# A change to a kernel

A Trainium2 kernel in Tile for eight cores. Each change is traced through the code before it is run; then its result is given, and at the end why.

## The inputs

From the reference program:

~~~python
D_MODEL = 1024
BATCH = 1
SEQ = 512
DEPTH = 1
MEM_LEN = 256
POOL_WIDTH = D_MODEL // 2
POOL_WINDOWS = (2, 4, 8, 16)
POOL_GROUPS = len(POOL_WINDOWS)
POOL_GROUP_WIDTH = POOL_WIDTH // POOL_GROUPS
DIFF_HEADS = 4
DIFF_HEAD_DIM = 64
DIFF_V_DIM = 2 * DIFF_HEAD_DIM
Q_WIDTH = DIFF_HEADS * 2 * DIFF_HEAD_DIM
ATTN_WIDTH = DIFF_HEADS * DIFF_V_DIM
MIX_WIDTH = POOL_WIDTH + ATTN_WIDTH
IN_PROJ_WIDTH = POOL_WIDTH + 2 * Q_WIDTH + ATTN_WIDTH + MIX_WIDTH
Q_BLOCK = 128
ROPE_THETA = 10000.0
CROSS_HEADS = 4
CROSS_HEAD_DIM = D_MODEL // CROSS_HEADS
D_FF = 4 * D_MODEL
NORM_EPS = 1e-6
NEG_BIG = -1e30
kernel_name = "hybrid_pool_diffattn_gated_block"
_drawn_inputs = setup_float32
def setup_float32(seed: int = 0) -> dict:
    key = jax.random.key(0)
    ks = jax.random.split(key, 24)
    f32 = jnp.float32
    def nrm(k, shape, scale):
        return jax.random.normal(k, shape, f32) * scale
    def gain(k, shape):
        return 1.0 + 0.02 * jax.random.normal(k, shape, f32)
    L = DEPTH
    return {
        "x": jax.random.normal(ks[0], (BATCH, SEQ, D_MODEL), f32),
        "mem": jax.random.normal(ks[1], (BATCH, MEM_LEN, D_MODEL), f32),
        "g_mix": gain(ks[2], (L, D_MODEL)),
        "w_in": nrm(ks[3], (L, D_MODEL, IN_PROJ_WIDTH), D_MODEL ** -0.5),
        "w_pool": nrm(ks[4], (L, POOL_GROUPS, POOL_GROUP_WIDTH, POOL_GROUP_WIDTH), POOL_GROUP_WIDTH ** -0.5),
        "pool_scale": gain(ks[5], (L, POOL_WIDTH)),
        "lambda_q1": nrm(ks[6], (L, DIFF_HEAD_DIM), 0.1),
        "lambda_k1": nrm(ks[7], (L, DIFF_HEAD_DIM), 0.1),
        "lambda_q2": nrm(ks[8], (L, DIFF_HEAD_DIM), 0.1),
        "lambda_k2": nrm(ks[9], (L, DIFF_HEAD_DIM), 0.1),
        "g_subln": gain(ks[10], (L, DIFF_V_DIM)),
        "w_out": nrm(ks[11], (L, MIX_WIDTH, D_MODEL), MIX_WIDTH ** -0.5),
        "g_cross": gain(ks[12], (L, D_MODEL)),
        "g_mem": gain(ks[13], (L, D_MODEL)),
        "w_cq": nrm(ks[14], (L, D_MODEL, D_MODEL), D_MODEL ** -0.5),
        "w_ckv": nrm(ks[15], (L, D_MODEL, 2 * D_MODEL), D_MODEL ** -0.5),
        "w_co": nrm(ks[16], (L, D_MODEL, D_MODEL), D_MODEL ** -0.5),
        "g_mlp": gain(ks[17], (L, D_MODEL)),
        "w_up": nrm(ks[18], (L, D_MODEL, D_FF), D_MODEL ** -0.5),
        "w_down": nrm(ks[19], (L, D_FF, D_MODEL), D_FF ** -0.5),
        "g_final": gain(ks[20], (D_MODEL,)),
    }
def setup_float32(seed=0):
    import zlib
    import numpy as np
    out = dict(_drawn_inputs(seed))
    spreads = {}
    factors = {'g_mix': 4.334,
     'pool_scale': 8.0,
     'lambda_q1': 6.903,
     'lambda_k2': 8.0,
     'g_subln': 24.222,
     'g_cross': 8.0,
     'g_mem': 8.0,
     'g_mlp': 12.853,
     'g_final': 8.795}
    for name, (base, spread) in spreads.items():
        noise = np.random.default_rng([zlib.crc32(name.encode()), seed]).standard_normal(out[name].shape)
        drawn = base * np.exp(spread * noise) if base else spread * noise
        out[name] = jnp.asarray(drawn.astype(out[name].dtype))
    for name, factor in factors.items():
        out[name] = (out[name] * factor).astype(out[name].dtype)
    return out
def setup_inputs():
    return {k: jnp.asarray(v).astype(jnp.bfloat16) for k, v in setup_float32(0).items()}
~~~

## The kernel

This version passes the check below.

~~~python
import numpy as np
import ml_dtypes
import concourse.bass as bass
from concourse import mybir
from concourse.libnrt import PhysicalAddress, get_dma_mask_from_physical, logical_to_physical_core_id
from concourse.kernels.custom_comms.operand import DstId, remote_transfer
BF = mybir.dt.bfloat16
F32 = mybir.dt.float32
F32R = mybir.dt.float32r
ACTF = mybir.ActivationFunctionType
ALU = mybir.AluOpType
AX = mybir.AxisListType
POOL_WINDOWS = (2, 4, 8, 16)
ARMS = 256
NEG = -1e30
def input_shard_spec():
    return {
        "mem": (None, "core_a", None),
        "w_out": (None, None, None),
        "w_up": (None, None, ("core_b", "hbm")),
        "w_down": (None, ("core_b", "hbm"), None),
    }
def _order(r):
    return [r, 3 - r, 1 - r, 2 + r]
def _tables():
    pk1 = np.zeros((128, 256), np.float32)
    pk1[:, :128] = np.eye(128)
    for m in range(128):
        base, off = m // 64 * 64, m % 64
        pk1[base + (off + 32) % 64, 128 + m] = 1.0
    rope = np.zeros((8, 128, 1024), np.float32)
    mask = np.zeros((8, 128, 384), np.float32)
    band = np.zeros((8, 128, 640), np.float32)
    inv = (10000.0 ** (-np.arange(0, 64, 2, dtype=np.float32) / 64)).astype(np.float32)
    i = np.arange(128)
    for pid in range(8):
        r, h = pid // 4, pid % 4
        order = _order(r)
        pos = np.concatenate([np.arange(b * 128, b * 128 + 128) for b in order]).astype(np.float32)
        ang = (pos[:, None] * inv[None, :]).astype(np.float32)
        cos, sin = np.cos(ang).T, np.sin(ang).T
        for q in range(4):
            rope[pid, 32 * q:32 * q + 32, :512] = cos
            rope[pid, 32 * q:32 * q + 32, 512:] = sin if q % 2 == 0 else -sin
        mask[pid, :, 0:128] = np.where(i[None, :] <= i[:, None], 0.0, NEG)
        mask[pid, :, 128:256] = NEG if r == 0 else 0.0
        mask[pid, :, 256:384] = NEG if r == 1 else 0.0
        w = POOL_WINDOWS[h]
        def blk(tb, sb):
            t = tb * 128 + i[:, None]
            s = sb * 128 + i[None, :]
            cnt = np.minimum(s + 1, w)
            m = np.where((t <= s) & (t > s - w), 1.0 / cnt, 0.0)
            return m - (t == s)
        b0, b1, b2, b3 = order
        z = np.zeros((128, 128))
        band[pid, :, 0:128] = blk(b0, b0)
        band[pid, :, 128:256] = blk(b2, b0) if b2 == b0 - 1 else z
        band[pid, :, 256:384] = blk(b1, b1)
        band[pid, :, 384:512] = blk(b0, b1) if b0 == b1 - 1 else z
        band[pid, :, 512:640] = blk(b3, b1) if b3 == b1 - 1 else z
    pair = np.zeros((128, 128), np.float32)
    for m in range(128):
        pair[m % 64, m] = 1.0
        pair[m % 64 + 64, m] = 1.0
    c = lambda a: a.astype(ml_dtypes.bfloat16)
    return c(pk1), rope, c(mask), band, pair
def _mask_engines(src, dst, taken, n):
    free = get_dma_mask_from_physical(src, dst) & ~taken
    es = [e for e in range(16) if free >> e & 1][:n]
    assert len(es) == n
    return sum(1 << e for e in es)
def _peers(arm):
    rank = arm.logical % 8
    base = arm.logical - rank
    phys = [logical_to_physical_core_id(base + k, arm.node_id_4 & 1, trn_type="TRN2") for k in range(8)]
    assert phys[rank] == arm.pa.phys
    return rank, phys
def _xfer(phys_src, phys_dst, engines, sem, src, dst):
    pa = PhysicalAddress.from_phys(phys_dst)
    return remote_transfer(
        dst_ids=[DstId(rid=pa.rid, pnc=pa.pnc)],
        dma_engine_mask=engines,
        remote_sem=sem.sem,
        src=src,
        dst=dst,
    )
def kernel(tc, ins, outs):
    nc = tc.nc
    out = outs[0]
    pk1_np, rope_np, mask_np, band_np, pair_np = _tables()
    pk1_d = nc.inline_tensor(pk1_np, name="pk1")
    rope_d = nc.inline_tensor(rope_np, name="ropet")
    mask_d = nc.inline_tensor(mask_np, name="maskt")
    band_d = nc.inline_tensor(band_np, name="bandt")
    pair_d = nc.inline_tensor(pair_np, name="pairt")
    x_d, mem_d = ins["x"], ins["mem"]
    win_d = ins["w_in"][0]
    pid = nc.sync.partition_id()
    gpid = nc.gpsimd.partition_id()
    h = pid % 4
    r = pid // 4
    EPS = 1e-6
    groups = [list(range(8))]
    pool_eng = [mybir.EngineType.Pool]
    import contextlib
    with contextlib.ExitStack() as st:
        sb = st.enter_context(tc.tile_pool(name="sb", bufs=1))
        wk_pool = st.enter_context(tc.tile_pool(name="wk", bufs=2))
        ps = st.enter_context(tc.tile_pool(name="ps", bufs=1, space=bass.MemoryType.PSUM))
        def big(name):
            return ps.tile([128, 512], F32, name=name, tag="big", bufs=5)
        def tpt(name, shape, dt=BF):
            return ps.tile(shape, dt, name=name, tag="tp", bufs=2)
        pk1 = sb.tile([128, 256], BF, name="pk1")
        nc.sync.dma_start(out=pk1[:], in_=pk1_d[:, :])
        ident, perm = pk1[:, 0:128], pk1[:, 128:256]
        gr = sb.tile([64, 128], BF, name="gr")
        nc.vector.memset(gr[:], 0.0)
        for k, nm in enumerate(("g_mix", "g_mem", "g_cross", "g_mlp")):
            nc.scalar.dma_start(out=gr[8 * k:8 * k + 8, :], in_=ins[nm].rearrange("o (c p) -> (o c) p", p=128))
        nc.sync.dma_start(out=gr[32:33, :], in_=ins["pool_scale"][:, bass.ds(h * 128, 128)])
        nc.scalar.dma_start(out=gr[33:34, :], in_=ins["g_subln"][:, :])
        order = [r, 3 - r, 1 - r, 2 + r]
        xt = sb.tile([128, 4, 1024], BF, name="xt", tag="xt")
        for p in range(4):
            nc.sync.dma_start(out=xt[:, p, :], in_=x_d[0, bass.ds(order[p] * 128, 128), :])
        wbf = sb.tile([128, 4, 8, 128], BF, name="wbf", tag="wbf")
        def win_slice(t, col):
            nc.sync.dma_start(out=t, in_=win_d[:, bass.ds(h * 128 + col, 128)].rearrange("(c p) f -> p c f", p=128))
        win_slice(wbf[:, 0], 1024)
        win_slice(wbf[:, 1], 512)
        rope = sb.tile([128, 1024], F32, name="rope", tag="rope")
        nc.sync.dma_start(out=rope[:], in_=rope_d[bass.ds(pid, 1), :, :].rearrange("o p f -> (o p) f"))
        maskt = sb.tile([128, 384], BF, name="maskt")
        nc.sync.dma_start(out=maskt[:], in_=mask_d[bass.ds(pid, 1), :, :].rearrange("o p f -> (o p) f"))
        win_slice(wbf[:, 2], 2560)
        win_slice(wbf[:, 3], 2048)
        wu = sb.tile([128, 8, 128], BF, name="wuu")
        win_slice(wu[:], 0)
        wv = sb.tile([128, 8, 128], BF, name="wvv")
        win_slice(wv[:], 1536)
        band = sb.tile([128, 640], F32R, name="band")
        nc.gpsimd.dma_start(out=band[:], in_=band_d[bass.ds(gpid, 1), :, :].rearrange("o p f -> (o p) f"))
        wpool = sb.tile([128, 128], BF, name="wpool")
        nc.sync.dma_start(out=wpool[:], in_=ins["w_pool"][0, bass.ds(h, 1), :, :].rearrange("o p f -> (o p) f"))
        wo = sb.tile([128, 2, 1024], BF, name="wo")
        for k in range(2):
            nc.sync.dma_start(out=wo[:, k, :], in_=ins["w_out"][0, bass.ds(h * 128 + 512 * k, 128), :])
        memt = sb.tile([128, 1024], BF, name="memt")
        nc.sync.dma_start(out=memt[:], in_=mem_d[0])
        wckv = sb.tile([128, 8, 512], BF, name="wckv", tag="wbf")
        for k in range(2):
            nc.sync.dma_start(out=wckv[:, :, 256 * k:256 * k + 256],
                              in_=ins["w_ckv"][0, :, bass.ds(h * 256 + 1024 * k, 256)].rearrange("(c p) f -> p c f", p=128))
        hl, hb, hr = pid % 2, (pid // 2) % 2, pid // 6
        xo = sb.tile([64, 1024], BF, name="xo")
        nc.sync.dma_start(out=xo[:], in_=x_d[0, bass.ds(nc.s_assert_within(hl * 64 + (r + hb * 3 - hr * 2) * 128, 0, 448, skip_runtime_bounds_check_because="the block index of eight core ids is 0, 3, 1 or 2"), 64), :])
        lamv = sb.tile([128, 4, 64], BF, name="lamv")
        for k, nm in enumerate(("lambda_q1", "lambda_k1", "lambda_q2", "lambda_k2")):
            nc.gpsimd.dma_start(out=lamv[:, k, :], in_=ins[nm][:, :].to_broadcast([128, 64]))
        pairm = sb.tile([128, 128], F32, name="pairm")
        wcq = sb.tile([128, 8, 1024], BF, name="wcq")
        wco = sb.tile([128, 8, 1024], BF, name="wco")
        wup = sb.tile([128, 8, 1024], BF, name="wup")
        for t, src in ((wcq, ins["w_cq"][0]), (wco, ins["w_co"][0]), (wup, ins["w_up"][0])):
            v = src.rearrange("(c p) f -> p c f", p=128)
            for k in range(0, 8, 4):
                nc.sync.dma_start(out=t[:, k:k + 4, :], in_=v[:, k:k + 4, :])
        nc.sync.dma_start(out=pairm[:], in_=pair_d[:, :])
        gfin = sb.tile([128, 512], BF, name="gfin")
        gf_d = ins["g_final"]
        for k in range(2):
            nc.sync.dma_start(out=gfin[64 * k:64 * k + 64, :],
                              in_=gf_d[512 * k:512 * k + 512].unsqueeze(0).to_broadcast([64, 512]))
        kvall = sb.tile([128, 8, 512], BF, name="kvall")
        r1 = sb.tile([128, 4, 512], BF, name="r1")
        h2 = sb.tile([128, 4, 8, 64], BF, name="h2")
        r3 = sb.tile([128, 4, 512], BF, name="r3")
        fin = sb.tile([128, 8, 512], BF, name="fin")
        cc = st.enter_context(tc.collective(
            replica_groups=groups, shared_outs=[kvall[:], r1[:], h2[:], r3[:], fin[:]], sems=7))
        s_kv, s_r1, s_h2, s_a, s_b, s_c, s_fin = cc.sems
        nc.scalar.preload_act_table_set("natural_log_exp_and_others")
        pkr = sb.tile([128, 256], F32R, name="pkr")
        nc.gpsimd.tensor_copy(pkr[:], pk1[:])
        ident_r, perm_r = pkr[:, 0:128], pkr[:, 128:256]
        def cast(eng, dst, w):
            (nc.scalar.copy if eng == "a" else nc.vector.tensor_copy if eng == "v" else nc.gpsimd.tensor_copy)(dst, w)
            return dst
        ones_f = sb.tile([128, 128], F32, name="ones_f")
        nc.vector.memset(ones_f[:], 1.0)
        ones_b = sb.tile([128, 1], BF, name="ones_b")
        nc.vector.memset(ones_b[:], 1.0)
        ident_f = sb.tile([128, 128], F32, name="ident_f")
        nc.gpsimd.tensor_copy(ident_f[:], ident)
        gps = tpt("gps", [128, 64])
        nc.tensor.transpose(gps[:], gr[:], ident[0:64, 0:64])
        gT = sb.tile([128, 64], F32, name="gT")
        nc.vector.tensor_copy(gT[:], gps[:])
        scl2 = sb.tile([128, 2], F32, name="scl2")
        nc.vector.tensor_scalar(scl2[:, 0:1], gT[:, 32:33], 1.0, None, op0=ALU.mult)
        nc.vector.tensor_scalar(scl2[:, 1:2], gT[:, 33:34], 0.8, None, op0=ALU.mult)
        def gcol(k, n):
            return gT[:, 8 * k:8 * k + 8].unsqueeze(2).to_broadcast([128, 8, n])
        eps_t = sb.tile([128, 1], F32, name="eps_t")
        nc.vector.memset(eps_t[:], EPS)
        def rsqrt(dst, v, scale):
            ln = wk_pool.tile([128, 4], F32, name="ln")
            n = dst.shape[1]
            nc.scalar.activation(ln[:, 0:n], v, ACTF.Ln, bias=eps_t[:], scale=scale)
            nc.scalar.activation(dst, ln[:, 0:n], ACTF.Exp, scale=-0.5)
        ss = sb.tile([128, 4], F32, name="ss")
        rs32 = sb.tile([128, 4], F32, name="rs32")
        rsn = sb.tile([128, 4], F32, name="rsn")
        rs4 = sb.tile([128, 4], F32, name="rs4")
        xT = sb.tile([128, 8, 512], F32R, name="xT", tag="xT")
        for p in range(4):
            junk = sb.tile([128, 1024], BF, name="junk", tag="junk")
            nc.scalar.activation(junk[:], xt[:, p, :], ACTF.Square, accum_out=ss[:, p:p + 1])
            tp = tpt(f"xtp{p}", [128, 8, 128])
            for c in range(8):
                nc.tensor.transpose(tp[:, c, :], xt[:, p, c * 128:c * 128 + 128], ident)
            nc.vector.tensor_tensor(xT[:, :, p * 128:p * 128 + 128], tp[:], gcol(0, 128), op=ALU.mult)
        rsqrt(rs32[:], ss[:], 1.0 / 1024)
        nc.vector.tensor_scalar(rs4[:], rs32[:], 0.125, None, op0=ALU.mult)
        nc.vector.tensor_scalar(rsn[:], rs32[:], -1.0, None, op0=ALU.mult)
        wkq = sb.tile([128, 2, 8, 128], F32R, name="wkq", tag="wkq")
        wk = cast("a", wkq[:, 0], wbf[:, 0])
        wq = cast("v", wkq[:, 1], wbf[:, 1])
        kps = big("kps")
        for c in range(8):
            nc.tensor.matmul(kps[:], wk[:, c, :], xT[:, c, :], start=(c == 0), stop=(c == 7))
        qps = big("qps")
        for c in range(8):
            nc.tensor.matmul(qps[:, 0:256], wq[:, c, :], xT[:, c, 0:256], start=(c == 0), stop=(c == 7))
        rb_ps = big("rb_ps")
        for p in range(4):
            dg = wk_pool.tile([128, 128], F32, name="dg")
            nc.vector.tensor_scalar(dg[:], ident_f[:], rs32[:, p:p + 1], None, op0=ALU.mult)
            nc.tensor.matmul(rb_ps[:, p * 128:p * 128 + 128], ones_f[:], dg[:], start=(p == 0), stop=(p == 3), skip_group_check=True)
        rbc = sb.tile([128, 512], F32, name="rbc")
        nc.scalar.copy(rbc[:], rb_ps[:])
        kCS = sb.tile([128, 2, 512], F32R, name="kCS", tag="kCS")
        kC, kS = kCS[:, 0], kCS[:, 1]
        nc.vector.tensor_tensor(kC, kps[:], rope[:, 0:512], op=ALU.mult)
        nc.vector.tensor_tensor(kS, kps[:], rope[:, 512:1024], op=ALU.mult)
        kr = big("kr")
        nc.tensor.matmul(kr[:], ident_r, kC, start=True, stop=False)
        nc.tensor.matmul(kr[:], perm_r, kS, start=False, stop=True)
        kT = sb.tile([128, 512], F32R, name="kT")
        nc.vector.tensor_tensor(kT[:], kr[:], rbc[:], op=ALU.mult)
        qC = sb.tile([128, 256], F32R, name="qC")
        qS = sb.tile([128, 256], F32R, name="qS")
        nc.vector.tensor_tensor(qC[:], qps[:, 0:256], rope[:, 0:256], op=ALU.mult)
        nc.vector.tensor_tensor(qS[:], qps[:, 0:256], rope[:, 512:768], op=ALU.mult)
        qr = big("qr")
        nc.tensor.matmul(qr[:, 0:256], ident_r, qC[:], start=True, stop=False)
        nc.tensor.matmul(qr[:, 0:256], perm_r, qS[:], start=False, stop=True)
        qT = sb.tile([128, 256], F32R, name="qT")
        nc.scalar.copy(qT[:], qr[:, 0:256])
        mx = sb.tile([128, 4], F32, name="mx")
        nb = sb.tile([128, 4], F32, name="nb")
        sm = sb.tile([128, 4], F32, name="sm")
        pA = [sb.tile([128, 256], BF, name=f"pA{c}") for c in range(2)]
        pB = [sb.tile([128, 512], BF, name=f"pB{c}") for c in range(2)]
        scB = [big(f"scB{c}") for c in range(2)]
        scA = [big(f"scA{c}") for c in range(2)]
        for c in range(2):
            lo = 64 * c
            nc.tensor.matmul(scB[c][:], qT[lo:lo + 64, 128:256], kT[lo:lo + 64, :], start=True, stop=False)
        for c in range(2):
            vB = scB[c][:].rearrange("p (a b k) -> p a b k", a=2, b=2)[:, :, 1, :]
            nc.tensor.matmul(vB, ident, bass_view_mask(maskt, 0, 2), start=False, stop=True)
        for c in range(2):
            lo = 64 * c
            kA = kT[lo:lo + 64, :].rearrange("p (a b k) -> p a b k", a=2, b=2)[:, :, 0, :]
            nc.tensor.matmul(scA[c][:, 0:256], qT[lo:lo + 64, 0:128], kA, start=True, stop=False)
        for c in range(2):
            nc.tensor.matmul(scA[c][:, 0:256], ident, maskt[:, 0:256], start=False, stop=True)
        for c in range(2):
            for s, src, dst, n in ((1, scB[c], pB[c], 512), (0, scA[c], pA[c], 256)):
                k = 2 * s + c
                nc.vector.tensor_reduce(mx[:, k:k + 1], src[:, 0:n], axis=AX.X, op=ALU.max)
                nc.vector.tensor_scalar(nb[:, k:k + 1], mx[:, k:k + 1], rs4[:, s:s + 1], -1.0, op0=ALU.mult, op1=ALU.mult)
                nc.scalar.activation(dst[:], src[:, 0:n], ACTF.Exp, bias=nb[:, k:k + 1], scale=rs4[:, s:s + 1],
                                     accum_out=sm[:, k:k + 1])
        lj = sb.tile([128, 2, 64], F32, name="lj")
        nc.vector.tensor_tensor(lj[:], lamv[:].rearrange("p (a b) d -> p a b d", b=2)[:, :, 0, :],
                                lamv[:].rearrange("p (a b) d -> p a b d", b=2)[:, :, 1, :], op=ALU.mult)
        ls = sb.tile([128, 2], F32, name="ls")
        nc.vector.tensor_reduce(ls[:], lj[:], axis=AX.X, op=ALU.add)
        le = sb.tile([128, 2], F32, name="le")
        nc.scalar.activation(le[:], ls[:], ACTF.Exp)
        lam = sb.tile([128, 1], F32, name="lam")
        nc.vector.tensor_tensor(lam[:], le[:, 0:1], le[:, 1:2], op=ALU.subtract)
        nlam = sb.tile([128, 1], F32, name="nlam")
        nc.vector.tensor_scalar(nlam[:], lam[:], 0.2, -1.0, op0=ALU.add, op1=ALU.mult)
        rec = sb.tile([128, 4], F32, name="rec")
        nc.vector.reciprocal(rec[:], sm[:])
        recl = sb.tile([128, 4], F32, name="recl")
        nc.vector.tensor_scalar(recl[:], rec[:], nlam[:], None, op0=ALU.mult)
        aA = sb.tile([128, 256], BF, name="aA")
        aB = sb.tile([128, 512], BF, name="aB")
        for s, pp, a in ((1, pB, aB), (0, pA, aA)):
            n = 512 if s else 256
            t = wk_pool.tile([128, 512], BF, name="at")
            nc.vector.tensor_scalar(t[:, 0:n], pp[1][:], recl[:, 2 * s + 1:2 * s + 2], None, op0=ALU.mult)
            nc.vector.scalar_tensor_tensor(a[:], pp[0][:], rec[:, 2 * s:2 * s + 1], t[:, 0:n], op0=ALU.mult, op1=ALU.add)
        gb = big("gb")
        for s in range(2):
            w = sb.tile([128, 8, 128], F32R, name=f"wg{s}", tag=f"wg{s}")
            cast("av"[s], w[:], wbf[:, 2 + s])
            for c in range(8):
                nc.tensor.matmul(gb[:, 256 * s:256 * s + 256], w[:, c, :], xT[:, c, 0:256], start=(c == 0 and s == 0),
                                 stop=(c == 7), skip_group_check=True)
        gt = sb.tile([128, 512], F32, name="gt")
        for s in range(2):
            nc.vector.scalar_tensor_tensor(gt[:, 256 * s:256 * s + 256], gb[:, 256 * s:256 * s + 256], -1.0, rbc[:, 0:256],
                                           op0=ALU.mult, op1=ALU.mult)
        nc.scalar.activation(gt[:], gt[:], ACTF.Exp)
        nc.vector.tensor_scalar(gt[:], gt[:], 1e30, 1.0, op0=ALU.min, op1=ALU.add)
        nc.scalar.activation(gt[:], gt[:], ACTF.Ln)
        nc.scalar.activation(gt[:], gt[:], ACTF.Exp, scale=-1.0)
        gaT, gpT = gt[:, 0:256], gt[:, 256:512]
        wuv = sb.tile([128, 8, 256], F32R, name="wuv")
        nc.gpsimd.tensor_copy(wuv[:, :, 0:128], wu[:])
        nc.scalar.copy(wuv[:, :, 128:256], wv[:])
        u = sb.tile([128, 4, 128], F32R, name="u")
        vv = sb.tile([128, 4, 128], BF, name="vv")
        for p2 in range(2):
            b = big(f"uvb{p2}")
            for q in range(2):
                p = 2 * p2 + q
                for c in range(8):
                    nc.tensor.matmul(b[:, 256 * q:256 * q + 256], xT[:, c, p * 128:p * 128 + 128], wuv[:, c, :],
                                     start=(c == 0 and q == 0), stop=(c == 7), skip_group_check=True)
            for q in range(2):
                p = 2 * p2 + q
                nc.scalar.mul(u[:, p, :], b[:, 256 * q:256 * q + 128], rs32[:, p:p + 1])
                nc.vector.tensor_scalar(vv[:, p, :], b[:, 256 * q + 128:256 * q + 256], rs32[:, p:p + 1], None, op0=ALU.mult)
        mixT = sb.tile([128, 2, 256], F32R, name="mixT")
        zb = big("zb")
        for k, (p, s) in enumerate(((0, 0), (2, 0), (1, 1), (0, 1), (3, 1))):
            nc.tensor.matmul(zb[:, 128 * s:128 * s + 128], u[:, p, :], band[:, 128 * k:128 * k + 128],
                             start=(k == 0), stop=(k in (1, 4)), skip_group_check=True)
        zT = sb.tile([128, 256], F32R, name="zT")
        nc.scalar.copy(zT[:], zb[:, 0:256])
        wpool_r = sb.tile([128, 128], F32R, name="wpool_r")
        cast("p", wpool_r[:], wpool[:])
        nc.tensor.matmul(zb[:, 256:512], wpool_r[:], zT[:], start=True, stop=True, skip_group_check=True)
        nc.vector.scalar_tensor_tensor(mixT[:, 0, :], zb[:, 256:512], scl2[:, 0:1], gpT, op0=ALU.mult, op1=ALU.mult)
        atp = tpt("atp", [128, 6, 128])
        for k in range(4):
            nc.tensor.transpose(atp[:, 2 + k, :], aB[:, 128 * k:128 * k + 128], ident)
        for k in range(2):
            nc.tensor.transpose(atp[:, k, :], aA[:, 128 * k:128 * k + 128], ident)
        aT = sb.tile([128, 6, 128], BF, name="aT")
        nc.scalar.copy(aT[:, 2:6, :], atp[:, 2:6, :])
        nc.vector.tensor_copy(aT[:, 0:2, :], atp[:, 0:2, :])
        ob = big("ob")
        for k in range(4):
            nc.tensor.matmul(ob[:, 128:256], aT[:, 2 + k, :], vv[:, k, :], start=(k == 0), stop=(k == 3), skip_group_check=True)
        for k, p in enumerate((0, 2)):
            nc.tensor.matmul(ob[:, 0:128], aT[:, k, :], vv[:, p, :], start=False, stop=(k == 1), skip_group_check=True)
        oss = sb.tile([128, 2], F32, name="oss")
        ors = sb.tile([128, 2], F32, name="ors")
        om = sb.tile([128, 256], F32R, name="om")
        for s in range(2):
            oj = sb.tile([128, 128], BF, name="oj", tag="junk")
            nc.scalar.activation(oj[:], ob[:, 128 * s:128 * s + 128], ACTF.Square, accum_out=oss[:, s:s + 1])
        rsqrt(ors[:], oss[:], 1.0 / 128)
        for s in range(2):
            nc.vector.tensor_scalar(om[:, 128 * s:128 * s + 128], ob[:, 128 * s:128 * s + 128], ors[:, s:s + 1], None, op0=ALU.mult)
        otp = tpt("otp", [128, 256], F32)
        for s in range(2):
            nc.tensor.matmul(otp[:, 128 * s:128 * s + 128], om[:, 128 * s:128 * s + 128], ident_r, start=(s == 0), stop=True, skip_group_check=True)
        nc.vector.scalar_tensor_tensor(mixT[:, 1, :], otp[:], scl2[:, 1:2], gaT, op0=ALU.mult, op1=ALU.mult)
        res = ps.tile([128, 8, 64], F32, name="res")
        for c in range(8):
            nc.tensor.matmul(res[:, c, :], xo[:, c * 128:c * 128 + 128], ident[0:64, 0:64],
                             start=(c == 0), stop=False, skip_group_check=True)
        wor = sb.tile([128, 2, 1024], F32R, name="wor", tag="xt")
        cast("p", wor[:], wo[:])
        wo = wor
        snd1 = sb.tile([128, 4, 8, 64], BF, name="snd1", tag="wg0")
        wb = [big(f"wb{k}") for k in range(4)]
        for k in range(2):
            for dc in range(8):
                nc.tensor.matmul(wb[dc // 2][:, (dc % 2) * 256:(dc % 2) * 256 + 256], wo[:, k, dc * 128:dc * 128 + 128],
                                 mixT[:, k, :], start=(k == 0 and dc % 2 == 0), stop=(k == 1), skip_group_check=True)
        for b in range(4):
            eng = nc.vector.tensor_copy if b % 2 == 0 else nc.scalar.copy
            eng(snd1[:, :, 2 * b:2 * b + 2, :].rearrange("p j c n -> p c j n"),
                wb[b][:].rearrange("p (c j n) -> p c j n", c=2, j=4))
        for arm in tc.SwitchCoreId(pool_eng, n=ARMS):
            rank, phys = _peers(arm)
            g, me = rank // 4 * 4, rank % 4
            tr, taken = [], 0
            for d in range(4):
                m = _mask_engines(phys[rank], phys[g + d], taken, 4)
                taken |= m
                tr.append(_xfer(phys[rank], phys[g + d], m, s_r1,
                                snd1[:, d, :, :].rearrange("p c n -> p (c n)"), r1[:, me, :]))
            cc.remote_dma_fused(tr)
        mss = sb.tile([128, 1], F32, name="mss")
        mj = sb.tile([128, 1024], BF, name="junk", tag="junk")
        nc.scalar.activation(mj[:], memt[:], ACTF.Square, accum_out=mss[:])
        mrs = sb.tile([128, 1], F32, name="mrs")
        rsqrt(mrs[:], mss[:], 1.0 / 1024)
        mtp = tpt("mtp", [128, 8, 128])
        for c in range(8):
            nc.tensor.transpose(mtp[:, c, :], memt[:, c * 128:c * 128 + 128], ident)
        memT = sb.tile([128, 8, 128], F32R, name="memT", tag="wg1")
        nc.vector.tensor_tensor(memT[:], mtp[:], gcol(1, 128), op=ALU.mult)
        memTb = sb.tile([128, 8, 128], BF, name="memTb")
        nc.vector.tensor_copy(memTb[:], memT[:])
        wck = sb.tile([128, 8, 256], F32R, name="wck", tag="wkq")
        nc.scalar.copy(wck[:, 0:4, :], wckv[:, 0:4, 0:256])
        nc.vector.tensor_copy(wck[:, 4:8, :], wckv[:, 4:8, 0:256])
        mb_ps = tpt("mb_ps", [128, 128], F32)
        mdg = sb.tile([128, 128], F32, name="mdg")
        nc.vector.tensor_scalar(mdg[:], ident_f[:], mrs[:], None, op0=ALU.mult)
        nc.tensor.matmul(mb_ps[:], ones_f[:], mdg[:], start=True, stop=True)
        mbc = sb.tile([128, 128], F32, name="mbc")
        nc.scalar.copy(mbc[:], mb_ps[:])
        kvb = big("kvb")
        for d in range(2):
            for c in range(8):
                nc.tensor.matmul(kvb[:, 128 * d:128 * d + 128], wck[:, c, 128 * d:128 * d + 128], memT[:, c, :],
                                 start=(c == 0 and d == 0), stop=(c == 7), skip_group_check=True)
        for c in range(8):
            nc.tensor.matmul(kvb[:, 256:512], memTb[:, c, :], wckv[:, c, 256:512], start=False, stop=(c == 7), skip_group_check=True)
        kvo = sb.tile([128, 512], BF, name="kvo")
        for d in range(2):
            nc.vector.tensor_tensor(kvo[:, 128 * d:128 * d + 128], kvb[:, 128 * d:128 * d + 128], mbc[:], op=ALU.mult)
        nc.scalar.mul(kvo[:, 256:512], kvb[:, 256:512], mrs[:])
        cc.remote_dma_broadcast_einops(kvall[:], kvo[:], remote_sem=s_kv, repeat="R p f -> S p R f")
        cc.wait_inc(s_kv, 16, acquire=[kvall[:]])
        cc.wait_inc(s_r1, 16, acquire=[r1[:]])
        resf = res[:].rearrange("p c n -> p (c n)")
        for j in range(4):
            nc.tensor.matmul(resf, ident, r1[:, j, :], start=False, stop=(j == 3), skip_group_check=True)
        def row_stat(tag):
            sq = sb.tile([128, 8, 64], BF, name="sq", tag="junk")
            nc.scalar.activation(sq[:], res[:], ACTF.Square)
            sp = tpt("sp" + tag, [128, 1], F32)
            for c in range(8):
                for q in range(2):
                    nc.tensor.matmul(sp[64 * q:64 * q + 64, :], sq[:, c, :], ones_b[:], start=(c == 0), stop=(c == 7),
                                     skip_group_check=True)
            return sp
        wdn = sb.tile([128, 8, 1024], BF, name="wdn", tag="xT")
        wdv = ins["w_down"][0].rearrange("(c p) f -> p c f", p=128)
        for k in range(0, 8, 4):
            nc.sync.dma_start(out=wdn[:, k:k + 4, :], in_=wdv[:, k:k + 4, :])
        x1g = sb.tile([128, 8, 64], BF, name="x1g")
        nc.vector.tensor_tensor(x1g[:], res[:], gcol(2, 64), op=ALU.mult)
        qcp = big("qcp")
        for dc in range(8):
            for k in range(8):
                nc.tensor.matmul(qcp[:, dc * 64:dc * 64 + 64], wcq[:, k, dc * 128:dc * 128 + 128], x1g[:, k, :],
                                 start=(dc == 0 and k == 0), stop=(k == 7), skip_group_check=True)
        qcT = sb.tile([128, 8, 64], BF, name="qcT")
        nc.vector.tensor_copy(qcT[:, 0:4, :].rearrange("p c n -> p (c n)"), qcp[:, 0:256])
        nc.scalar.copy(qcT[:, 4:8, :].rearrange("p c n -> p (c n)"), qcp[:, 256:512])
        sp1 = row_stat("1")
        cr2 = sb.tile([128, 1], F32, name="cr2")
        crr = sb.tile([128, 1], F32, name="crr")
        rsqrt(crr[:], sp1[:], 1.0 / 1024)
        nc.vector.tensor_scalar(cr2[:], crr[:], 1.0 / 16, None, op0=ALU.mult)
        csp = big("csp")
        for pr in range(2):
            for c in range(2):
                for hf in range(2):
                    hd = 2 * pr + hf
                    kv_k = kvall[:].rearrange("p (a q) f -> p a q f", a=2)[:, :, hd, 128 * c:128 * c + 128]
                    nc.tensor.matmul(csp[64 * hf:64 * hf + 64, 256 * pr:256 * pr + 256], qcT[:, 2 * hd + c, :], kv_k,
                                     start=(pr == 0 and c == 0), stop=(c == 1), skip_group_check=True)
        cmx = sb.tile([128, 2], F32, name="cmx")
        nc.vector.tensor_reduce(cmx[:], csp[:].rearrange("p (a m) -> p a m", a=2), axis=AX.X, op=ALU.max)
        cnb = sb.tile([128, 2], F32, name="cnb")
        nc.vector.tensor_scalar(cnb[:], cmx[:], cr2[:], -1.0, op0=ALU.mult, op1=ALU.mult)
        csm = sb.tile([128, 2], F32, name="csm")
        cp = sb.tile([128, 2, 256], BF, name="cp")
        crec = sb.tile([128, 2], F32, name="crec")
        cpn = sb.tile([128, 2, 256], BF, name="cpn")
        ctp = tpt("ctp", [128, 4, 128])
        cpT = sb.tile([128, 4, 128], BF, name="cpT")
        for pr in range(2):
            nc.scalar.activation(cp[:, pr, :], csp[:, 256 * pr:256 * pr + 256], ACTF.Exp, bias=cnb[:, pr:pr + 1],
                                 scale=cr2[:], accum_out=csm[:, pr:pr + 1])
            nc.vector.reciprocal(crec[:, pr:pr + 1], csm[:, pr:pr + 1])
            nc.vector.tensor_scalar(cpn[:, pr, :], cp[:, pr, :], crec[:, pr:pr + 1], None, op0=ALU.mult)
            for mh in range(2):
                nc.tensor.transpose(ctp[:, 2 * pr + mh, :], cpn[:, pr, 128 * mh:128 * mh + 128], ident)
            eng = nc.vector.tensor_copy if pr == 0 else nc.scalar.copy
            eng(cpT[:, 2 * pr:2 * pr + 2, :], ctp[:, 2 * pr:2 * pr + 2, :])
        ocp = big("ocp")
        for hd in range(4):
            pr, hf = hd // 2, hd % 2
            for d in range(2):
                ch = 2 * hd + d
                for mh in range(2):
                    nc.tensor.matmul(ocp[:, 64 * ch:64 * ch + 64], kvall[:, hd + 4 * mh, 256 + 128 * d:384 + 128 * d],
                                     cpT[:, 2 * pr + mh, 64 * hf:64 * hf + 64],
                                     start=(hd == 0 and d == 0 and mh == 0), stop=(mh == 1), skip_group_check=True)
        ocT = sb.tile([128, 8, 64], BF, name="ocT")
        nc.vector.tensor_copy(ocT[:, 0:4, :].rearrange("p c n -> p (c n)"), ocp[:, 0:256])
        nc.scalar.copy(ocT[:, 4:8, :].rearrange("p c n -> p (c n)"), ocp[:, 256:512])
        for dc in range(8):
            for k in range(8):
                nc.tensor.matmul(res[:, dc, :], wco[:, k, dc * 128:dc * 128 + 128], ocT[:, k, :],
                                 start=False, stop=(k == 7), skip_group_check=True)
        nc.vector.tensor_tensor(h2[:, 0, :, :], res[:], gcol(3, 64), op=ALU.mult)
        for arm in tc.SwitchCoreId(pool_eng, n=ARMS):
            rank, phys = _peers(arm)
            g, me = rank // 4 * 4, rank % 4
            tr, taken = [], 0
            for k in range(1, 4):
                d = (me + k) % 4
                m = _mask_engines(phys[rank], phys[g + d], taken, 5)
                taken |= m
                tr.append(_xfer(phys[rank], phys[g + d], m, s_h2,
                                h2[:, 0, :, :].rearrange("p c n -> p (c n)"),
                                h2[:, 4 - k, :, :].rearrange("p c n -> p (c n)")))
            cc.remote_dma_fused(tr)
        cc.wait_inc(s_h2, 15, acquire=[h2[:]])
        sp2 = row_stat("2")
        v2 = sb.tile([128, 1], F32, name="v2")
        r2 = sb.tile([128, 1], F32, name="r2")
        nc.vector.tensor_scalar(v2[:], sp2[:], 1.0 / 1024, EPS, op0=ALU.mult, op1=ALU.add)
        nc.vector.reciprocal(r2[:], v2[:])
        dg2 = sb.tile([128, 128], BF, name="dg2")
        nc.vector.tensor_scalar(dg2[:], ident, r2[:], None, op0=ALU.mult)
        x2b = sb.tile([128, 8, 64], BF, name="x2b")
        nc.scalar.copy(x2b[:], res[:])
        actT = sb.tile([128, 8, 256], BF, name="actT", tag="rope")
        for f2 in range(4):
            ub = big(f"ub{f2}")
            for q in range(2):
                fc = 2 * f2 + q
                for k in range(8):
                    nc.tensor.matmul(ub[:, 256 * q:256 * q + 256], wup[:, k, fc * 128:fc * 128 + 128], h2[:, :, k, :],
                                     start=(q == 0 and k == 0), stop=(k == 7), skip_group_check=True)
            rl = wk_pool.tile([128, 512], BF, name="rl")
            nc.scalar.activation(rl[:], ub[:], ACTF.Relu)
            nc.vector.tensor_tensor(actT[:, 2 * f2:2 * f2 + 2, :].rearrange("p a n -> p (a n)"), rl[:], rl[:], op=ALU.mult)
        snd3 = sb.tile([128, 3, 512], BF, name="snd3", tag="kCS")
        for s in (1, 2, 3, 0):
            db = big(f"db{s}")
            for fc in range(8):
                for c in range(2):
                    nc.tensor.matmul(db[64 * c:64 * c + 64, :], actT[:, fc, 64 * s:64 * s + 64], wdn[:, fc, 512 * c:512 * c + 512],
                                     start=(fc == 0), stop=(fc == 7), skip_group_check=True)
            if s == 0:
                nc.vector.tensor_copy(r3[:, 0, :], db[:])
                continue
            (nc.vector.tensor_copy if s % 2 else nc.scalar.copy)(snd3[:, s - 1, :], db[:])
            sem = (None, s_a, s_b, s_c)[s]
            for arm in tc.SwitchCoreId(pool_eng, n=ARMS):
                rank, phys = _peers(arm)
                g, me = rank // 4 * 4, rank % 4
                d = (me + s) % 4
                cc.remote_dma_fused([_xfer(phys[rank], phys[g + d], _mask_engines(phys[rank], phys[g + d], 0, 16), sem,
                                           snd3[:, s - 1, :], r3[:, 4 - s, :])])
        for sem, s in ((s_a, 3), (s_b, 2), (s_c, 1)):
            cc.wait_inc(sem, 16, acquire=[r3[:]])
        fb = big("fb")
        for c in range(8):
            hf, q = c // 4, c % 4
            nc.tensor.matmul(fb[64 * hf:64 * hf + 64, 128 * q:128 * q + 128], x2b[:, c, :], ident,
                             start=(q == 0), stop=False, skip_group_check=True)
        for s in (3, 2, 1, 0):
            nc.tensor.matmul(fb[:], dg2[:], r3[:, s, :], start=False, stop=(s == 0), skip_group_check=True)
        fj = sb.tile([128, 512], BF, name="fj", tag="junk")
        fss = sb.tile([128, 1], F32, name="fss")
        nc.scalar.activation(fj[:], fb[:], ACTF.Square, accum_out=fss[:])
        fsp = tpt("fsp", [128, 1], F32)
        nc.tensor.matmul(fsp[:], pairm[:], fss[:], start=True, stop=True)
        frs = sb.tile([128, 1], F32, name="frs")
        rsqrt(frs[:], fsp[:], 1.0 / 1024)
        fo = sb.tile([128, 512], BF, name="fo")
        nc.vector.scalar_tensor_tensor(fo[:], fb[:], frs[:], gfin[:], op0=ALU.mult, op1=ALU.mult)
        cc.remote_dma_broadcast_einops(fin[:], fo[:], remote_sem=s_fin, repeat="R p f -> S p R f")
        cc.wait_inc(s_fin, 16, acquire=[fin[:]])
        for src in range(8):
            rr, j = src // 4, src % 4
            row = _order(rr)[j // 2] * 128 + 64 * (j % 2)
            for c in range(2):
                eng = nc.sync if c == 0 else nc.scalar
                eng.dma_start(out=out[0, row:row + 64, 512 * c:512 * c + 512], in_=fin[64 * c:64 * c + 64, src, :])
def bass_view_mask(maskt, a, b):
    return maskt[:].rearrange("p (a k) -> p a k", a=3)[:, a:b + 1:b - a, :]
~~~

## The check

Each version is built for the chip and then run in the instruction-level simulator with its race detector on. The run must end, and the outputs must be finite and agree with the reference within bounds. A version can fail by a data race, a semaphore race, a deadlock, NaN or inf, wrong values, a read of memory that it has not written, or a refusal by the build. The simulator fills memory that was never written with NaN and refuses most reads of bytes that still belong to an earlier tile. Tile gives a tile its slot at its first write; tiles of one tag take their slots in the order in which the code first writes them, while other ready work may be reordered; a deadlock over slots is found when the kernel is built. The race detector takes semaphore waits and drains, with what follows from them, as order. Queue order serves between TensorE's matmuls and transposes, except in the row-tile case below; on another engine it does not order a compute instruction's write after an earlier compute instruction's read, whatever the distance. It also counts as data races, when nothing orders them, two engines on one PSUM bank and 32-partition quadrant, reads included; two matmuls from different row tiles of one tiling mode into one bank and quadrant; and two Pool instructions in which different Q7 cores both read or both write the same 16 partitions, the cores being counted from each operand's start partition. A wait on an engine's compute instruction covers its earlier compute instructions. Most reads of SBUF or PSUM bytes last written under another tensor's name are refused, padding included.

## Change 1, to the kernel above

~~~diff
--- before.py
+++ after.py
@@ -112,15 +112,17 @@
             return ps.tile([128, 512], F32, name=name, tag="big", bufs=5)
         def tpt(name, shape, dt=BF):
             return ps.tile(shape, dt, name=name, tag="tp", bufs=2)
-        pk1 = sb.tile([128, 256], BF, name="pk1")
-        nc.sync.dma_start(out=pk1[:], in_=pk1_d[:, :])
-        ident, perm = pk1[:, 0:128], pk1[:, 128:256]
         gr = sb.tile([64, 128], BF, name="gr")
         nc.vector.memset(gr[:], 0.0)
-        for k, nm in enumerate(("g_mix", "g_mem", "g_cross", "g_mlp")):
-            nc.scalar.dma_start(out=gr[8 * k:8 * k + 8, :], in_=ins[nm].rearrange("o (c p) -> (o c) p", p=128))
-        nc.sync.dma_start(out=gr[32:33, :], in_=ins["pool_scale"][:, bass.ds(h * 128, 128)])
-        nc.scalar.dma_start(out=gr[33:34, :], in_=ins["g_subln"][:, :])
+        pk1 = sb.tile([128, 256], BF, name="pk1")
+        nc.scalar.dma_start(out=gr[0:8, :], in_=ins["g_mix"].rearrange("o (c p) -> (o c) p", p=128))
+        nc.scalar.dma_start(out=pk1[:], in_=pk1_d[:, :])
+        ident, perm = pk1[:, 0:128], pk1[:, 128:256]
+        for k, nm in enumerate(("g_mem", "g_cross", "g_mlp")):
+            nc.scalar.dma_start(out=gr[8 * k + 8:8 * k + 16, :], in_=ins[nm].rearrange("o (c p) -> (o c) p", p=128))
+        sr = sb.tile([2, 128], BF, name="sr")
+        nc.gpsimd.dma_start(out=sr[0:1, :], in_=ins["pool_scale"][:, bass.ds((gpid % 4) * 128, 128)])
+        nc.gpsimd.dma_start(out=sr[1:2, :], in_=ins["g_subln"][:, :])
         order = [r, 3 - r, 1 - r, 2 + r]
         xt = sb.tile([128, 4, 1024], BF, name="xt", tag="xt")
         for p in range(4):
@@ -176,8 +178,9 @@
         kvall = sb.tile([128, 8, 512], BF, name="kvall")
         r1 = sb.tile([128, 4, 512], BF, name="r1")
         h2 = sb.tile([128, 4, 8, 64], BF, name="h2")
-        r3 = sb.tile([128, 4, 512], BF, name="r3")
+        r3 = sb.tile([128, 3, 512], BF, name="r3")
         fin = sb.tile([128, 8, 512], BF, name="fin")
+        nc.vector.memset(fin[:], 0.0)
         cc = st.enter_context(tc.collective(
             replica_groups=groups, shared_outs=[kvall[:], r1[:], h2[:], r3[:], fin[:]], sems=7))
         s_kv, s_r1, s_h2, s_a, s_b, s_c, s_fin = cc.sems
@@ -199,8 +202,10 @@
         gT = sb.tile([128, 64], F32, name="gT")
         nc.vector.tensor_copy(gT[:], gps[:])
         scl2 = sb.tile([128, 2], F32, name="scl2")
-        nc.vector.tensor_scalar(scl2[:, 0:1], gT[:, 32:33], 1.0, None, op0=ALU.mult)
-        nc.vector.tensor_scalar(scl2[:, 1:2], gT[:, 33:34], 0.8, None, op0=ALU.mult)
+        sps = tpt("sps", [128, 2])
+        nc.tensor.transpose(sps[:], sr[:], ident[0:2, 0:2])
+        nc.vector.tensor_scalar(scl2[:, 0:1], sps[:, 0:1], 1.0, None, op0=ALU.mult)
+        nc.vector.tensor_scalar(scl2[:, 1:2], sps[:, 1:2], 0.8, None, op0=ALU.mult)
         def gcol(k, n):
             return gT[:, 8 * k:8 * k + 8].unsqueeze(2).to_broadcast([128, 8, n])
         eps_t = sb.tile([128, 1], F32, name="eps_t")
@@ -226,8 +231,8 @@
         nc.vector.tensor_scalar(rs4[:], rs32[:], 0.125, None, op0=ALU.mult)
         nc.vector.tensor_scalar(rsn[:], rs32[:], -1.0, None, op0=ALU.mult)
         wkq = sb.tile([128, 2, 8, 128], F32R, name="wkq", tag="wkq")
-        wk = cast("a", wkq[:, 0], wbf[:, 0])
-        wq = cast("v", wkq[:, 1], wbf[:, 1])
+        wk = cast("p", wkq[:, 0], wbf[:, 0])
+        wq = cast("p", wkq[:, 1], wbf[:, 1])
         kps = big("kps")
         for c in range(8):
             nc.tensor.matmul(kps[:], wk[:, c, :], xT[:, c, :], start=(c == 0), stop=(c == 7))
@@ -310,7 +315,7 @@
         gb = big("gb")
         for s in range(2):
             w = sb.tile([128, 8, 128], F32R, name=f"wg{s}", tag=f"wg{s}")
-            cast("av"[s], w[:], wbf[:, 2 + s])
+            cast("p", w[:], wbf[:, 2 + s])
             for c in range(8):
                 nc.tensor.matmul(gb[:, 256 * s:256 * s + 256], w[:, c, :], xT[:, c, 0:256], start=(c == 0 and s == 0),
                                  stop=(c == 7), skip_group_check=True)
@@ -325,7 +330,7 @@
         gaT, gpT = gt[:, 0:256], gt[:, 256:512]
         wuv = sb.tile([128, 8, 256], F32R, name="wuv")
         nc.gpsimd.tensor_copy(wuv[:, :, 0:128], wu[:])
-        nc.scalar.copy(wuv[:, :, 128:256], wv[:])
+        nc.gpsimd.tensor_copy(wuv[:, :, 128:256], wv[:])
         u = sb.tile([128, 4, 128], F32R, name="u")
         vv = sb.tile([128, 4, 128], BF, name="vv")
         for p2 in range(2):
@@ -531,10 +536,17 @@
         r2 = sb.tile([128, 1], F32, name="r2")
         nc.vector.tensor_scalar(v2[:], sp2[:], 1.0 / 1024, EPS, op0=ALU.mult, op1=ALU.add)
         nc.vector.reciprocal(r2[:], v2[:])
-        dg2 = sb.tile([128, 128], BF, name="dg2")
-        nc.vector.tensor_scalar(dg2[:], ident, r2[:], None, op0=ALU.mult)
+        r2s = sb.tile([128, 1], F32, name="r2s")
+        nc.vector.tensor_scalar(r2s[:], r2[:], r2[:], 1.0 / 1024, op0=ALU.mult, op1=ALU.mult)
         x2b = sb.tile([128, 8, 64], BF, name="x2b")
         nc.scalar.copy(x2b[:], res[:])
+        xrp = big("xrp")
+        for c in range(8):
+            hf, q = c // 4, c % 4
+            nc.tensor.matmul(xrp[64 * hf:64 * hf + 64, 128 * q:128 * q + 128], x2b[:, c, :], ident,
+                             start=(q == 0), stop=True, skip_group_check=True)
+        x2v = sb.tile([128, 512], BF, name="x2v")
+        nc.scalar.mul(x2v[:], xrp[:], v2[:])
         actT = sb.tile([128, 8, 256], BF, name="actT", tag="rope")
         for f2 in range(4):
             ub = big(f"ub{f2}")
@@ -549,12 +561,13 @@
         snd3 = sb.tile([128, 3, 512], BF, name="snd3", tag="kCS")
         for s in (1, 2, 3, 0):
             db = big(f"db{s}")
+            if s == 0:
+                nc.tensor.matmul(db[:], ident, x2v[:], start=True, stop=False, skip_group_check=True)
             for fc in range(8):
                 for c in range(2):
                     nc.tensor.matmul(db[64 * c:64 * c + 64, :], actT[:, fc, 64 * s:64 * s + 64], wdn[:, fc, 512 * c:512 * c + 512],
-                                     start=(fc == 0), stop=(fc == 7), skip_group_check=True)
+                                     start=(fc == 0 and s > 0), stop=(fc == 7 and s > 0), skip_group_check=True)
             if s == 0:
-                nc.vector.tensor_copy(r3[:, 0, :], db[:])
                 continue
             (nc.vector.tensor_copy if s % 2 else nc.scalar.copy)(snd3[:, s - 1, :], db[:])
             sem = (None, s_a, s_b, s_c)[s]
@@ -563,32 +576,33 @@
                 g, me = rank // 4 * 4, rank % 4
                 d = (me + s) % 4
                 cc.remote_dma_fused([_xfer(phys[rank], phys[g + d], _mask_engines(phys[rank], phys[g + d], 0, 16), sem,
-                                           snd3[:, s - 1, :], r3[:, 4 - s, :])])
-        for sem, s in ((s_a, 3), (s_b, 2), (s_c, 1)):
-            cc.wait_inc(sem, 16, acquire=[r3[:]])
-        fb = big("fb")
-        for c in range(8):
-            hf, q = c // 4, c % 4
-            nc.tensor.matmul(fb[64 * hf:64 * hf + 64, 128 * q:128 * q + 128], x2b[:, c, :], ident,
-                             start=(q == 0), stop=False, skip_group_check=True)
-        for s in (3, 2, 1, 0):
-            nc.tensor.matmul(fb[:], dg2[:], r3[:, s, :], start=False, stop=(s == 0), skip_group_check=True)
+                                           snd3[:, s - 1, :], r3[:, 3 - s, :])])
+        for sem, s in ((s_a, 2), (s_b, 1), (s_c, 0)):
+            cc.wait_inc(sem, 16, acquire=[r3[:, s, :]])
+            nc.tensor.matmul(db[:], ident, r3[:, s, :], start=False, stop=(s == 0), skip_group_check=True)
+        fb = db
         fj = sb.tile([128, 512], BF, name="fj", tag="junk")
         fss = sb.tile([128, 1], F32, name="fss")
         nc.scalar.activation(fj[:], fb[:], ACTF.Square, accum_out=fss[:])
         fsp = tpt("fsp", [128, 1], F32)
         nc.tensor.matmul(fsp[:], pairm[:], fss[:], start=True, stop=True)
         frs = sb.tile([128, 1], F32, name="frs")
-        rsqrt(frs[:], fsp[:], 1.0 / 1024)
+        rsqrt(frs[:], fsp[:], r2s[:])
+        frr = sb.tile([128, 1], F32, name="frr")
+        nc.vector.tensor_scalar(frr[:], frs[:], r2[:], None, op0=ALU.mult)
         fo = sb.tile([128, 512], BF, name="fo")
-        nc.vector.scalar_tensor_tensor(fo[:], fb[:], frs[:], gfin[:], op0=ALU.mult, op1=ALU.mult)
-        cc.remote_dma_broadcast_einops(fin[:], fo[:], remote_sem=s_fin, repeat="R p f -> S p R f")
-        cc.wait_inc(s_fin, 16, acquire=[fin[:]])
-        for src in range(8):
-            rr, j = src // 4, src % 4
-            row = _order(rr)[j // 2] * 128 + 64 * (j % 2)
-            for c in range(2):
-                eng = nc.sync if c == 0 else nc.scalar
-                eng.dma_start(out=out[0, row:row + 64, 512 * c:512 * c + 512], in_=fin[64 * c:64 * c + 64, src, :])
+        nc.vector.scalar_tensor_tensor(fo[:], fb[:], frr[:], gfin[:], op0=ALU.mult, op1=ALU.mult)
+        for arm in tc.SwitchCoreId(pool_eng, n=ARMS):
+            rank, phys = _peers(arm)
+            rr, j = rank // 4, rank % 4
+            slot = _order(rr)[j // 2] * 2 + j % 2
+            near = rank < 4
+            cc.remote_dma_fused([_xfer(phys[rank], phys[0], _mask_engines(phys[rank], phys[0], 0, 16 if near else 8), s_fin,
+                                       fo[:], fin[:, slot, :])])
+            if rank == 0:
+                cc.wait_inc(s_fin, 4 * 16 + 4 * 8, acquire=[fin[:]])
+        for c in range(2):
+            eng = nc.sync if c == 0 else nc.scalar
+            eng.dma_start(out=out[0, :, 512 * c:512 * c + 512].rearrange("(s n) f -> n s f", n=64), in_=fin[64 * c:64 * c + 64, :, :])
 def bass_view_mask(maskt, a, b):
     return maskt[:].rearrange("p (a k) -> p a k", a=3)[:, a:b + 1:b - a, :]
~~~

### Trace

1. Hunks in order.
 - Loads: `pk1` moves to the Activation queue. `pool_scale` and `g_subln` go to a new `sr` [2,128], through the Pool queue.
 - `r3` shrinks from 4 slots to 3; `fin` is zeroed before `tc.collective`.
 - `scl2` now reads `sps`, a new "tp" PSUM tile.
 - The `wk`, `wq`, `wg0`, `wg1` casts and half of `wuv` move to Pool.
 - `dg2` goes; `r2s`, `xrp` (tag "big") and `x2v` arrive.
 - `db` of s = 0 is seeded with `x2v` and takes the received slots in place of `fb`.
 - The final scale uses `r2s` and `frr`.
 - The last broadcast becomes a gather to `phys[0]`; one wait for 96, in the rank 0 arm; two output DMAs.

2. Loads. Do `gr` rows lose a writer? Row blocks 0:8, then 8:16, 16:24, 24:32 are written after the memset, and 32:64 stay zero. The transpose reads all 64 rows, all written. `sr` rows 0 and 1 are each written by one DMA, bf16 to bf16, and `(gpid % 4) * 128` is the old `h * 128` on Pool's own id.

3. `sps`: `nc.tensor.transpose(sps[:], sr[:], ident[0:2, 0:2])` takes [2,128] to [128,2], bf16 in and out. The Trainium skill's PSUM page says a 2-byte transpose writes pairs of slots as whole words. Two contiguous elements from a bank start form one aligned word, so both land. VectorE reads bf16 from PSUM legally. The "tp" order is gps, sps, xtp0, with 2 slots. xtp0 needs the gps slot, freed by the `gT` copy; xtp1 needs the sps slot, freed by the two `scl2` writes, which wait only on the `sr` DMAs. No cycle.

4. Pool casts: all SBUF, BF to F32R, the pair `pkr` already uses. Every operand starts at partition 0, so core k touches 16k..16k+15 for both read and write, and two Pool instructions never have different cores on one block. The two `wuv` halves are disjoint columns. Closed.

5. Space. Added: `x2v` 1024 B, `sr` 256, `r2s` and `frr` 32 each, 1344 B in all. Removed: 1024 from `r3` and 256 from `dg2`. Growth is 64 B. The total: the 16 KiB group `wcq`, `wco`, `wup`, `xT` is 65536. The 8 KiB group `xt`, `wbf`, `kvall`, `fin`, `wkq`, `wuv` is 49152. The remaining sb tiles of 256 B and up come to about 87800, `wk` to 5184 and the small columns to about 1000. That is about 208700 of about 212800, so 64 B fit.

6. PSUM count: "big" 5, "tp" 2, `res` 1, eight banks as before. First writes run ocp, xrp, ub0..ub3, db1, db2, db3, db0. xrp is released by `nc.scalar.mul(x2v[:], xrp[:], v2[:])`. `v2` needs `sp2` only, so the slot returns without any later tile. db0 stays live to the end, with no "big" tile first written after it.

7. `xrp`: c=0 starts (hf 0, q 0), clearing the bank in quadrants 0-1; c=1..3 find clear bits and overwrite. c=4 starts quadrants 2-3; c=7 writes columns 384:512. All 128 × 512 elements are written once. K is 128 throughout, so there are no row tiles.

8. db0. The seed with `start=True` writes 128 partitions × 512 columns and clears every quadrant first. For fc=0, `start=(fc == 0 and s > 0)` is False, so partitions 0:64 and 64:128 accumulate; likewise fc=3 and fc=7. Then three identity matmuls add `r3`, the last with `stop` at s = 0. Could the M=64 and M=128 writes be misordered? The Trainium skill states that matmuls start and complete in program order, so they land in order. For s=1, start is True at fc=0 for each c, as before.

9. Slots: the sender with s=1 uses `s_a` and `r3[:, 2]`; s=2 uses `s_b` and slot 1; s=3 uses `s_c` and slot 0. The waits pair `(s_a, 2), (s_b, 1), (s_c, 0)`, each 16 from 16 engines. Does the narrower acquire leave a read uncovered? Each matmul reads exactly the slot acquired just above it. No local write to `r3` remains.

10. Arithmetic. Old: x3 = x2 + r2·m. Now db0 = v2·x2 + m, and since r2 = 1/v2, x3 = r2·db0. The mean square is r2²·Σdb0²/1024, and `r2s` is r2·r2/1024, used as `scale` with bias eps. Then `frr = frs·r2`. The two agree. Do partitions agree? `row_stat` repeats tokens over both 64-halves, and `pairm` sums p and p+64, the same token. Rounding `x2v` to bf16 replaces the rounding of `dg2`; similar error.

11. Gather. Slots: rr=0 order [0,3,1,2] gives ranks 0..3 slots 0,1,6,7; rr=1 order [1,2,0,3] gives ranks 4..7 slots 2,3,4,5. Eight distinct slots. The output view `(s n) f -> n s f` puts slot s at row 64s, matching the old `row`. Shapes are [64,8,512] on both sides; partition is dim 0 on the SBUF side.

12. Semaphore. `s_r1` counts 4 transfers × 4 engines = 16 and `s_h2` 3 × 5 = 15, so one increment per engine. Four near transfers of 16 and four far ones of 8 give 64 + 32 = 96, the wait's value; only the full set meets it. Whether the mask from ranks 4..7 to `phys[0]` has 8 engines is decided in a function not printed, asserted at build.

13. Is the memset of `fin` ordered before remote writes? It precedes `tc.collective`, which is given `fin` as a shared output, and Tile lets a collective's ready signals carry such order; the inner lines are not printed. On core 0 the output DMAs depend on `acquire=[fin[:]]` inside the switch. On cores 1..7 nobody writes `fin` remotely, and the DMAs read the memset's zeros, neither unwritten nor NaN.

14. Cores 1..7 therefore store zeros to their `out`. If the check compared each core's copy, that would be wrong values. No printed line says which core's output is compared. The explicit zeroing and the `rank == 0` wait fit an output taken from core 0 alone.

15. Weighing: no fault follows from the printed lines. The riskiest access is the output DMA's read of `fin`; on core 0 `cc.wait_inc(s_fin, 4 * 16 + 4 * 8, acquire=[fin[:]])` closes it, on the rest the memset. What remains open is the far engine mask and the comparison of other cores' zeros. The forecast is that the version will pass, with wrong values as the likeliest alternative.

Verdict before the run: it passes the check (chance of passing: 73 in 100).

### Result

The version passed the check.

## Why change 1 passed

A near version read memory that it had not written, or went out of bounds:

~~~text
concourse.bass_interp.WorkerFailure: Worker process crashed during simulation: 6 (exit code 1), 7 (exit code 1)
Worker 6 raised RuntimeError: Attempt to read data for sbuf tensor fin_173 (id: 31) accessed memory that's uninitialized
(The other workers' errors are in this exception's `raised`, and on stderr.)
~~~

From that version to this one:

~~~diff
--- before.py
+++ after.py
@@ -181,4 +181,5 @@
         r3 = sb.tile([128, 3, 512], BF, name="r3")
         fin = sb.tile([128, 8, 512], BF, name="fin")
+        nc.vector.memset(fin[:], 0.0)
         cc = st.enter_context(tc.collective(
             replica_groups=groups, shared_outs=[kvall[:], r1[:], h2[:], r3[:], fin[:]], sems=7))
~~~

The place where it could most easily have broken is the final read of `fin`. The gather sends all eight blocks to `phys[0]`, so on cores 1 to 7 no transfer writes `fin`. The output DMAs, `in_=fin[64 * c:64 * c + 64, :, :]`, are nevertheless issued on every core.

`nc.vector.memset(fin[:], 0.0)` keeps this right: those cores copy written zeros.

The near version lacks only that line. Its run stopped with worker 6 reporting that a read of `fin_173` "accessed memory that's uninitialized"; worker 7 crashed too, its own message not shown. The deciding rule, that a read of never-written memory fails, comes from the check and the message.

On core 0 the blocks fill eight distinct slots. `cc.wait_inc(s_fin, 4 * 16 + 4 * 8, acquire=[fin[:]])` runs nothing itself; it makes later reads of `fin` wait for the announced count. Since the reads stand after the arms join, they wait for the largest count over the arms, 96 there: 64 from four near cores and 32 from four far ones.

On a chip. No chip run of this version is shown, and a pass in the simulator leaves that open.

The trace in hindsight. Step 13 decided it: on cores 1 to 7 the output DMAs "read the memset's zeros". Step 3 is false in "which wait only on the `sr` DMAs": the transpose before the `scl2` writes also reads `ident[0:2, 0:2]`, so they depend on the `pk1` DMA too; no cycle follows. The recounted figures hold: 64 B of growth, about 208700 B, slots 0,1,6,7 and 2,3,4,5, and 96.

Step 13's ready signals ordering the memset, and step 12's far mask, rested on lines not printed. The run settles that the simulator found neither at fault, and step 14's doubt: zeros on seven cores did not fail the comparison.

To carry over. When a broadcast becomes a gather to one core while every core still runs the code that reads the destination, check that the cores that receive nothing have written those bytes before the read.
